# Fixed rotating one-slot pools for the feed-forward hidden tiles, with a new order of the output-side operand places

A Trainium2 kernel in Tile, reviewed for correctness before it was run.

## The reference

~~~python
import math
import jax, jax.numpy as jnp
from jax import lax
import numpy as np
D_MODEL = 1024
BATCH = 1
SEQ = 1024
DEPTH = 1
CHUNK = 64
N_MIXERS = 2
SB_HEADS = 16
SB_HEAD_DIM = D_MODEL // SB_HEADS
Q_BLOCK = 128
LRU_WIDTH = D_MODEL
LRU_BLOCKS = 16
LRU_BLOCK_W = LRU_WIDTH // LRU_BLOCKS
LRU_C = 8.0
CONV_W = 4
D_FF = 2816
NORM_EPS = 1e-6
kernel_name = "macaron_stickbreak_rglru_hybrid"
def rms_norm(x, gain):
    xf = x.astype(jnp.float32)
    y = xf * lax.rsqrt(jnp.mean(xf * xf, axis=-1, keepdims=True) + NORM_EPS)
    return (y * gain.astype(jnp.float32)).astype(x.dtype)
def swiglu(xn, w_in, w_out):
    gate, up = jnp.split(xn @ w_in, 2, axis=-1)
    return (jax.nn.silu(gate) * up) @ w_out
def stick_breaking_attention(xn, w_qkv, q_gain, k_gain, w_o):
    b, s, _ = xn.shape
    qkv = (xn @ w_qkv).reshape(b, s, 3, SB_HEADS, SB_HEAD_DIM)
    q = rms_norm(qkv[:, :, 0], q_gain).astype(jnp.float32).transpose(0, 2, 1, 3)
    k = rms_norm(qkv[:, :, 1], k_gain).astype(jnp.float32).transpose(0, 2, 1, 3)
    v = qkv[:, :, 2].astype(jnp.float32).transpose(0, 2, 1, 3)
    scale = 1.0 / math.sqrt(SB_HEAD_DIM)
    outs = []
    for blk in range(s // Q_BLOCK):
        lo = blk * Q_BLOCK
        hi = lo + Q_BLOCK
        z = jnp.einsum('bhqd,bhkd->bhqk', q[:, :, lo:hi], k[:, :, :hi]) * scale
        t_idx = lo + jnp.arange(Q_BLOCK)[:, None]
        s_idx = jnp.arange(hi)[None, :]
        mask = s_idx < t_idx
        log_beta = jax.nn.log_sigmoid(z)
        log_1m = jnp.where(mask, jax.nn.log_sigmoid(-z), 0.0)
        rev = lax.cumsum(log_1m, axis=3, reverse=True)
        rev_excl = jnp.concatenate([rev[..., 1:], jnp.zeros_like(rev[..., :1])], axis=-1)
        w = jnp.where(mask, jnp.exp(log_beta + rev_excl), 0.0)
        outs.append(jnp.einsum('bhqk,bhkd->bhqd', w, v[:, :, :hi]))
    o = jnp.concatenate(outs, axis=2)
    o = o.transpose(0, 2, 1, 3).reshape(b, s, SB_HEADS * SB_HEAD_DIM).astype(xn.dtype)
    return o @ w_o
def rglru_block(xn, w_in, conv_w, conv_b, w_r, b_r, w_i, b_i, lam, w_o):
    b, s, _ = xn.shape
    xb, yb = jnp.split(xn @ w_in, 2, axis=-1)
    y = jax.nn.gelu(yb, approximate=True)
    xpad = jnp.pad(xb, ((0, 0), (CONV_W - 1, 0), (0, 0)))
    xc = conv_b + sum(conv_w[j] * xpad[:, j:j + s] for j in range(CONV_W))
    xh = xc.reshape(b, s, LRU_BLOCKS, LRU_BLOCK_W)
    r = jax.nn.sigmoid(jnp.einsum('bsnc,ncd->bsnd', xh, w_r).reshape(b, s, LRU_WIDTH) + b_r)
    i = jax.nn.sigmoid(jnp.einsum('bsnc,ncd->bsnd', xh, w_i).reshape(b, s, LRU_WIDTH) + b_i)
    log_a = LRU_C * r.astype(jnp.float32) * jax.nn.log_sigmoid(lam.astype(jnp.float32))
    a = jnp.exp(log_a)
    mult = jnp.sqrt(-jnp.expm1(2.0 * log_a))
    u = mult * (i * xc).astype(jnp.float32)
    def combine(left, right):
        a_l, h_l = left
        a_r, h_r = right
        return a_l * a_r, a_r * h_l + h_r
    _, h = lax.associative_scan(combine, (a, u), axis=1)
    return (h.astype(xn.dtype) * y) @ w_o
def setup_inputs(seed: int = 0) -> dict:
    key = jax.random.key(seed)
    keys = iter(jax.random.split(key, 40))
    def normal(shape, scale):
        return jax.random.normal(next(keys), shape, jnp.float32) * scale
    def gain(n):
        return 1.0 + normal((n,), 0.02)
    def lam_init(n):
        a_c = jax.random.uniform(next(keys), (n,), jnp.float32, 0.9, 0.999)
        a = a_c ** (1.0 / LRU_C)
        return jnp.log(a) - jnp.log1p(-a)
    d, f, w = D_MODEL, D_FF, LRU_WIDTH
    p = {}
    p["x"] = normal((BATCH, SEQ, d), 1.0)
    p["l0_ff1_norm"] = gain(d)
    p["l0_ff1_w_in"] = normal((d, 2 * f), d ** -0.5)
    p["l0_ff1_w_out"] = normal((f, d), f ** -0.5)
    p["l0_mix_norm"] = gain(d)
    p["l0_sb_w_qkv"] = normal((d, 3 * SB_HEADS * SB_HEAD_DIM), d ** -0.5)
    p["l0_sb_q_norm"] = gain(SB_HEAD_DIM)
    p["l0_sb_k_norm"] = gain(SB_HEAD_DIM)
    p["l0_sb_w_o"] = normal((SB_HEADS * SB_HEAD_DIM, d), d ** -0.5)
    p["l0_ff2_norm"] = gain(d)
    p["l0_ff2_w_in"] = normal((d, 2 * f), d ** -0.5)
    p["l0_ff2_w_out"] = normal((f, d), f ** -0.5)
    p["l1_ff1_norm"] = gain(d)
    p["l1_ff1_w_in"] = normal((d, 2 * f), d ** -0.5)
    p["l1_ff1_w_out"] = normal((f, d), f ** -0.5)
    p["l1_mix_norm"] = gain(d)
    p["l1_lru_w_in"] = normal((d, 2 * w), d ** -0.5)
    p["l1_lru_conv_w"] = normal((CONV_W, w), CONV_W ** -0.5)
    p["l1_lru_conv_b"] = normal((w,), 0.01)
    p["l1_lru_w_r"] = normal((LRU_BLOCKS, LRU_BLOCK_W, LRU_BLOCK_W), LRU_BLOCK_W ** -0.5)
    p["l1_lru_b_r"] = normal((w,), 0.01)
    p["l1_lru_w_i"] = normal((LRU_BLOCKS, LRU_BLOCK_W, LRU_BLOCK_W), LRU_BLOCK_W ** -0.5)
    p["l1_lru_b_i"] = normal((w,), 0.01)
    p["l1_lru_lambda"] = lam_init(w)
    p["l1_lru_w_o"] = normal((w, d), w ** -0.5)
    p["l1_ff2_norm"] = gain(d)
    p["l1_ff2_w_in"] = normal((d, 2 * f), d ** -0.5)
    p["l1_ff2_w_out"] = normal((f, d), f ** -0.5)
    return p
def reference(x,
              l0_ff1_norm, l0_ff1_w_in, l0_ff1_w_out,
              l0_mix_norm, l0_sb_w_qkv, l0_sb_q_norm, l0_sb_k_norm, l0_sb_w_o,
              l0_ff2_norm, l0_ff2_w_in, l0_ff2_w_out,
              l1_ff1_norm, l1_ff1_w_in, l1_ff1_w_out,
              l1_mix_norm, l1_lru_w_in, l1_lru_conv_w, l1_lru_conv_b,
              l1_lru_w_r, l1_lru_b_r, l1_lru_w_i, l1_lru_b_i, l1_lru_lambda, l1_lru_w_o,
              l1_ff2_norm, l1_ff2_w_in, l1_ff2_w_out):
    ffn1 = [(l0_ff1_norm, l0_ff1_w_in, l0_ff1_w_out),
            (l1_ff1_norm, l1_ff1_w_in, l1_ff1_w_out)]
    ffn2 = [(l0_ff2_norm, l0_ff2_w_in, l0_ff2_w_out),
            (l1_ff2_norm, l1_ff2_w_in, l1_ff2_w_out)]
    mixers = [(l0_mix_norm, (l0_sb_w_qkv, l0_sb_q_norm, l0_sb_k_norm, l0_sb_w_o)),
              (l1_mix_norm, (l1_lru_w_in, l1_lru_conv_w, l1_lru_conv_b, l1_lru_w_r, l1_lru_b_r,
                             l1_lru_w_i, l1_lru_b_i, l1_lru_lambda, l1_lru_w_o))]
    for layer in range(DEPTH):
        n1, wi1, wo1 = ffn1[layer]
        x = x + 0.5 * swiglu(rms_norm(x, n1), wi1, wo1)
        mix_norm, mix_params = mixers[layer]
        xn = rms_norm(x, mix_norm)
        if layer % N_MIXERS == 0:
            x = x + stick_breaking_attention(xn, *mix_params)
        else:
            x = x + rglru_block(xn, *mix_params)
        n2, wi2, wo2 = ffn2[layer]
        x = x + 0.5 * swiglu(rms_norm(x, n2), wi2, wo2)
    return x
_drawn_inputs = setup_inputs
def setup_inputs(seed=0):
    import zlib
    import numpy as np
    out = dict(_drawn_inputs(seed))
    spreads = {}
    factors = {'l0_ff1_norm': 5.878,
     'l0_mix_norm': 4.449,
     'l0_sb_q_norm': 8.0,
     'l0_sb_k_norm': 8.0,
     'l0_ff2_norm': 8.0}
    for name, (base, spread) in spreads.items():
        noise = np.random.default_rng([zlib.crc32(name.encode()), seed]).standard_normal(out[name].shape)
        drawn = base * np.exp(spread * noise) if base else spread * noise
        out[name] = __import__('jax').numpy.asarray(drawn.astype(out[name].dtype))
    for name, factor in factors.items():
        out[name] = (out[name] * factor).astype(out[name].dtype)
    return out
~~~

## The kernel before

This version passed the check below.

~~~python
from contextlib import ExitStack, contextmanager
from functools import partial
import concourse.bass as bass
import concourse.tile as tile
from concourse import mybir
from concourse._compat import with_exitstack
from concourse.masks import make_identity
F32 = mybir.dt.float32
F32R = mybir.dt.float32r
I32 = mybir.dt.int32
AF = mybir.ActivationFunctionType
ALU = mybir.AluOpType
AX = mybir.AxisListType
PSUM = bass.MemoryType.PSUM
P = 128
T = 1024
D = 1024
F = 2816
H = 16
DH = 64
NT = T // P
KD = D // P
NJ = F // P
NP = H // 2
EPS = 1e-6
NHALF = 512
ORDER = (4, 5, 6, 7, 0, 1, 2, 3)
BANKS = {"bz": 3, "bq": 2, "bt": 2, "bo": 1, "ka": 2, "kc": 2, "kb": 4, "ma": 4, "mb": 4}
ON_POOL = {
    "k1", "last w5", "last w7", "w0", "w4", "w5", "wo0", "wo1", "wo2", "wo3", "wql0", "wql2", "wql3", "xl0",
    "xl2", "xl3", "xl4",
}
FILLS = ({2: 1, 1: 1, 0: 1, 8: 1}, {4: 1, 2: 2, 1: 1})
PLAN = (
    ("prep", 0, 1), ("use", 0, 1), ("prep", 1, 1), ("prep", 0, 0), ("prep", 1, 0), ("use", 0, 0),
    ("use", 1, 1), ("use", 1, 0),
)
PLAN_LAST = PLAN
RAW = 6
RH = 4
U_TILES = 18
PLACES = (0, 1, 2, 3, 9, 10, 11, 12, 4, 13, 14, 15, 5, 6, 7, 8)
IN_TURN = ("ka", "kc", "kb", "ma", "mb")
CHUNK = 256
NQ = NJ // 2
CHUNKS = ((0, 1), (2, 3), (4, 5), (6, 7), (8, 9), (10,))
SEVEN = (
    (5, "ma", True, (((0, 0), -1), ((0, 1), 1))),
    (1, "mb", True, (((0, 0), 1), ((1, 1), 1))),
    (4, "ma", True, (((1, 0), 1),)),
    (3, "mb", True, (((0, 1), 1), ((1, 1), 1))),
    (7, "ma", False, (((0, 0), 1),)),
    (2, "mb", True, (((1, 0), 1), ((1, 1), -1))),
    (6, "ma", True, (((1, 1), 1),)),
)
EARLY_CHUNKS = 3
BY_BLOCK = 3
SOON = 40
ON_POOL_H = {2: (1,), 6: (1, 3, 5)}
W_OF = {
    1: ((0, 0), (1, 1), "add"), 2: ((0, 0),), 3: ((0, 1), (1, 1), "subtract"), 4: ((1, 0), (0, 0), "subtract"),
    5: ((1, 1),), 6: ((0, 0), (0, 1), "add"), 7: ((1, 0), (1, 1), "add"),
}
H_OF = {
    1: ((0, 0), (1, 1), "add"), 2: ((0, 1), (1, 1), "add"), 3: ((0, 0),), 4: ((1, 1),), 5: ((0, 0), (1, 0), "add"),
    6: ((0, 1), (0, 0), "subtract"), 7: ((1, 0), (1, 1), "subtract"),
}
OFF = {"w": 0, "v": 20, "p": 60, "e": 0, "g": 5}
LAG = 1
SHARE = 7
EARLY = ("bq",)
ROUND = ("bq", "bt", "bq", "bt", "bo")
@with_exitstack
def macaron_kernel(ctx, tc, x, g1, w1_in, w1_out, gm, w_qkv, gq, gk, w_o, g2, w2_in, w2_out, out):
    nc = tc.nc
    act, dve, pool_e, pe, sp = nc.scalar, nc.vector, nc.gpsimd, nc.tensor, nc.sync
    cpool = ctx.enter_context(tc.tile_pool(name="cpool", bufs=1))
    dram = ctx.enter_context(tc.tile_pool(name="dram", bufs=1, space=bass.MemoryType.DRAM))
    turn = [0]
    place = {"u": 0, "rp": 0, "raw": 0, "rh": 0}
    def lane(name):
        return pool_e if name in ON_POOL else dve
    @contextmanager
    def pools(*names, side=None):
        with ExitStack() as s:
            yield {n: s.enter_context(tc.tile_pool(name=n, bufs=2, side=side, reuse_waits="tile")) for n in names}
    psum = []
    @contextmanager
    def banks(name):
        with tc.tile_pool(name=name, bufs=1, space=PSUM, reuse_waits="tile") as p:
            psum.append((p, {}))
            yield
            psum.pop()
    @contextmanager
    def sooner(n):
        n = min(n, tc.cur_priority)
        tc.cur_priority -= n
        yield
        tc.cur_priority += n
    def bank(tag):
        p, used = psum[-1]
        if tag not in IN_TURN:
            return p.tile([P, NHALF], F32, name=tag, bufs=BANKS[tag])
        i = used[tag] = (used.get(tag, -1) + 1) % BANKS[tag]
        return p.tile([P, NHALF], F32, name=f"{tag}{i}", bufs=1)
    def any_bank(tags=ROUND):
        turn[0] += 1
        return bank(tags[turn[0] % len(tags)])
    ident = cpool.tile([P, P], F32, name="ident")
    make_identity(nc, ident)
    below = cpool.tile([P, 16], F32, name="below")
    xh = cpool.tile([P, KD, T], F32R, name="xh")
    xl = cpool.tile([P, KD, T], F32R, name="xl")
    above = cpool.tile([P, 112], F32, name="above")
    pool_e.memset(below, 0.0)
    pool_e.memset(above, 0.0)
    x_keep = [dram.tile([T, D], F32, name=f"x_keep{i}") for i in range(2)]
    o_keep = dram.tile([NP * P, T], F32, name="o_keep")
    def split(raw, hi, lo, engine=None):
        act.activation(hi, raw, AF.Copy)
        (engine or dve).tensor_tensor(lo, raw, hi.bitcast(F32), op=ALU.subtract)
    def rsqrt(pool, ss, inv_n):
        shape = list(ss.shape)
        a = pool.tile(shape, F32, name="rs_a")
        ha = pool.tile(shape, F32, name="rs_ha")
        u = pool.tile(shape, F32, name="rs_u")
        y = pool.tile(shape, F32, name="rs_y")
        dve.tensor_scalar(a, ss, inv_n, EPS, op0=ALU.mult, op1=ALU.add)
        dve.tensor_scalar(y.bitcast(I32), a.bitcast(I32), -0.5, -550020641.0, op0=ALU.mult, op1=ALU.add)
        dve.tensor_scalar(ha, a, 0.5, None, op0=ALU.mult)
        for _ in range(3):
            dve.tensor_tensor(u, y, ha, op=ALU.mult)
            dve.tensor_tensor(u, u, y, op=ALU.mult)
            dve.scalar_tensor_tensor(out=y, in0=u, scalar=1.5, in1=y, op0=ALU.subtract, op1=ALU.mult)
        return y
    def load_gain(pl, g):
        t = pl["xs"].tile([P, D], F32, name="gain", bufs=1)
        sp.dma_start(t, g.broadcast_to([P, D]))
        return t
    HALVES = [slice(c * NHALF, (c + 1) * NHALF) for c in range(2)]
    def rows(tb):
        return slice(tb * P, (tb + 1) * P)
    def squares(pl, row, tbs, ss, halves=(0, 1)):
        for i, tb in enumerate(tbs):
            for h in halves:
                junk = pl["hs"].tile([P, NHALF], F32, name="hs", bufs=1)
                act.activation(junk, row(tb, h), AF.Square, accum_out=ss[:, i, h : h + 1])
    def norm(pl, row, tbs, gain, ss=None):
        n = len(tbs)
        if ss is None:
            ss = pl["xs"].tile([P, n, 2], F32, name="ss")
            squares(pl, row, tbs, ss)
        st = pl["xs"].tile([P, n], F32, name="st")
        dve.tensor_tensor(st, ss[:, :, 0], ss[:, :, 1], op=ALU.add)
        r = rsqrt(pl["xs"], st, 1.0 / D)
        turns = []
        for i, tb in enumerate(tbs):
            xs = pl["xs"].tile([P, D], F32, name="xs")
            for h in range(2):
                dve.scalar_tensor_tensor(
                    out=xs[:, HALVES[h]], in0=row(tb, h), scalar=r[:, i : i + 1], in1=gain[:, HALVES[h]],
                    op0=ALU.mult, op1=ALU.mult,
                )
            turns.append(partial(turned, xs, tb))
        return turns
    def turned(xs, tb, bk, tl=None):
        for d in range(2):
            tp = bank(bk)
            for k in range(4):
                pe.transpose(tp[:, k * P : (k + 1) * P], xs[:, (4 * d + k) * P : (4 * d + k + 1) * P], ident)
            dst = (slice(None), slice(4 * d, 4 * d + 4), slice(tb * P, (tb + 1) * P))
            tp = tp.rearrange("p (k c) -> p k c", c=P)
            split(tp, xh[dst], xl[dst])
            if tl is None:
                continue
            q = (slice(None), slice(None), slice(tb % 4 * P, (tb % 4 + 1) * P))
            t1, t2, t3, t4 = (t[q] for t in tl)
            if tb >= 4:
                act.activation(t4 if d else t1, tp, AF.Copy)
            elif d == 0:
                act.activation(t3, tp, AF.Copy)
                dve.tensor_tensor(t1, tp, t1, op=ALU.subtract)
            else:
                dve.tensor_tensor(t3, tp, t3, op=ALU.subtract)
                dve.tensor_tensor(t2, tp, t1, op=ALU.subtract)
                pool_e.tensor_tensor(t4, t4, t2, op=ALU.subtract)
    def mm3(dst, pairs, start=True, stop=True, onto=False):
        n = len(pairs)
        for i, ((ah, al), (bh, bl)) in enumerate(pairs):
            pe.matmul(dst, ah, bh, start=start and i == 0, stop=False, skip_group_check=onto)
            pe.matmul(dst, ah, bl, start=False, stop=False, skip_group_check=onto)
            pe.matmul(dst, al, bh, start=False, stop=stop and i == n - 1, skip_group_check=onto)
    def mixed(pl):
        return [pl[f"tl{i}"].tile([P, 4, NHALF], F32, name=f"tl{i}", bufs=1) for i in range(4)]
    def in_turn(pl, name, n, shape, dt):
        i = place[name] % n
        place[name] += 1
        return pl[f"{name}{i}"].tile(shape, dt, name=name, bufs=1)
    def raw_tile(pl):
        return in_turn(pl, "raw", RAW, [P, D], F32)
    def stream(pl, w_in, q, part):
        c0 = part * F + q * 2 * P
        halves = []
        for d in range(2):
            raw = raw_tile(pl).rearrange("p (k c) -> p k c", k=4)
            sp.dma_start(
                raw, w_in[d * NHALF : (d + 1) * NHALF, c0 : c0 + 2 * P].rearrange("(k p) c -> p k c", p=P)
            )
            halves.append(raw)
        return halves
    def columns(raw, j):
        return raw[:, :, j * P : (j + 1) * P]
    def operand_raw(pl, w_out, keep, m, c):
        qs = CHUNKS[c]
        n = len(qs)
        w_q = w_out.rearrange("(q j p) c -> p q j c", j=2, p=P)
        parts = []
        for j, h in W_OF[m][:2]:
            parts.append(raw_tile(pl).rearrange("p (q c) -> p q c", q=2)[:, :n])
            sp.dma_start(parts[-1], w_q[:, qs[0] : qs[0] + n, j, HALVES[h]])
        h = in_turn(pl, "rh", RH, [P, D], F32) if "rh0" in pl else raw_tile(pl)
        parts.append(h.rearrange("p (q c) -> p q c", q=2)[:, :n])
        sp.dma_start(parts[-1], keep[m][c])
        return parts
    def u_tile(pl):
        return in_turn(pl, "u", U_TILES, [P, 4, P], F32R)
    def small(pl, name):
        return pl[name].tile([P, NHALF], F32, name=name, bufs={"s": 5, "sf": 4, "g": 5, "h": 8}[name])
    def unit(pl, src, engine):
        hi, lo = u_tile(pl), u_tile(pl)
        split(src, hi, lo, engine)
        return hi, lo
    T0, T1 = HALVES[1], HALVES[0]
    def first_pair(pl, raws, turns):
        place["u"] = 0
        us = {
            (j, part): [unit(pl, columns(raws[part][d], j), pool_e) for d in range(2)]
            for j in range(2)
            for part in range(2)
        }
        turns = list(turns)
        hb = {}
        for t, c in ((0, T0), (1, T1)):
            ps = {key: bank("ka" if key[1] == 0 else "kc") for key in us}
            for c0 in range(0, NHALF, CHUNK):
                cc = slice(c.start + c0, c.start + c0 + CHUNK)
                for key, w in us.items():
                    if key == (1, 1) and turns:
                        turns.pop(0)()
                    mm3(
                        ps[key][:, c0 : c0 + CHUNK],
                        [
                            ((w[k // 4][0][:, k % 4], w[k // 4][1][:, k % 4]), (xh[:, k, cc], xl[:, k, cc]))
                            for k in range(KD)
                        ],
                    )
            for j in range(2):
                g, h = small(pl, "h"), small(pl, "h")
                act.activation(g, ps[j, 0], AF.Silu)
                dve.tensor_tensor(h, ps[j, 1], g, op=ALU.mult)
                hb[j, t] = h
        return hb
    def ffn_in(pl, w_in, keep, tl, hb, right, last):
        def put(q, hb):
            c = next(i for i, qs in enumerate(CHUNKS) if q in qs)
            for m in (3, 4, 1, 2, 6, 5, 7):
                of = H_OF[m]
                src = hb[of[0]]
                if len(of) == 3:
                    src = small(pl, "h")
                    dve.tensor_tensor(src, hb[of[0]], hb[of[1]], op=getattr(ALU, of[2]))
                sp.dma_start(keep[m][c][:, q - CHUNKS[c][0], :], src)
        parts = []
        for i in (0, 1, 3):
            hi, lo = (pl[f"t{i}{n}"].tile([P, 4, NHALF], F32R, name=f"t{i}{n}", bufs=1) for n in "hl")
            for k in (slice(0, 2), slice(2, 4)):
                split(tl[i][:, k], hi[:, k], lo[:, k])
            parts.append([(hi[:, k], lo[:, k]) for k in range(4)])
        split(tl[2], xh[:, 0:4, T1], xl[:, 0:4, T1])
        right.close()
        def quarter(d, c):
            return [(xh[:, 4 * d + k, c], xl[:, 4 * d + k, c]) for k in range(4)]
        b11, b21, b22 = quarter(0, T0), quarter(1, T0), quarter(1, T1)
        t1, t2, t4 = parts
        t3 = quarter(0, T1)
        def prepare(raw):
            a11, a12, a21, a22 = (columns(raw[d], j) for j in range(2) for d in range(2))
            f = {}
            us = {}
            def mix(n, x, y, op):
                f[n] = small(pl, "sf").rearrange("p (k c) -> p k c", c=P)
                dve.tensor_tensor(f[n], x, y, op=op)
            us["a11"] = unit(pl, a11, pool_e)
            mix("s1", a21, a22, ALU.add)
            us["s1"] = unit(pl, f["s1"], pool_e)
            mix("s2", f["s1"], a11, ALU.subtract)
            us["a12"] = unit(pl, a12, pool_e)
            us["s2"] = unit(pl, f["s2"], pool_e)
            mix("s4", a12, f["s2"], ALU.subtract)
            us["s4"] = unit(pl, f["s4"], pool_e)
            mix("s3", a11, a21, ALU.subtract)
            us["s3"] = unit(pl, f["s3"], pool_e)
            us["a22"] = unit(pl, a22, pool_e)
            return us
        def product(b, w, xs, fresh):
            mm3(b, [((w[0][:, k], w[1][:, k]), xs[k]) for k in range(4)], start=fresh, onto=not fresh)
        def seven(us, result):
            def copy(b):
                s = small(pl, "s")
                act.activation(s, b, AF.Copy)
                return s
            def out(j, t, b, s):
                dve.tensor_tensor(result(j, t), b, s, op=ALU.add)
            a, c = bank("ka"), bank("kc")
            product(a, us["a11"], b11, True)
            s1 = copy(a)
            product(c, us["s1"], t1, True)
            s5 = copy(c)
            b = bank("kb")
            product(b, us["a12"], b21, True)
            out(0, 0, b, s1)
            product(a, us["s2"], t2, False)
            s2 = copy(a)
            product(c, us["s4"], b22, False)
            out(0, 1, c, s2)
            product(a, us["s3"], t3, False)
            s3 = copy(a)
            out(1, 1, a, s5)
            b = bank("kb")
            product(b, us["a22"], t4, True)
            out(1, 0, b, s3)
        more = ExitStack()
        pl = pl | more.enter_context(pools("sf", "s", "g", side="right"))
        before = hb
        for q in range(1, NQ):
            gs, hb = {}, {}
            def gate(j, t):
                gs[j, t] = small(pl, "g")
                return gs[j, t]
            def up(j, t):
                hb[j, t] = small(pl, "h")
                return hb[j, t]
            with sooner(SOON if q == 1 else 0):
                us = prepare(stream(pl, w_in, q, 0))
            seven(us, gate)
            if q == 1:
                put(0, before)
            for g in gs.values():
                act.activation(g, g, AF.Silu)
            us = prepare(stream(pl, w_in, q, 1))
            if q == NQ - 1:
                last()
            seven(us, up)
            for k, h in hb.items():
                pool_e.tensor_tensor(h, h, gs[k], op=ALU.mult)
            put(q, hb)
        more.close()
    def ffn_out(pl, w_out, keep, x_from, ahead, at):
        place["rp"] = 0
        x_sb = [pl[f"x{h}"].tile([P, NT, NHALF], F32, name=f"x{h}", bufs=1) for h in range(2)]
        def room(n):
            i = PLACES[place["rp"] % len(PLACES)]
            place["rp"] += 1
            return pl[f"rp{i}"].tile([P, 2, NHALF], F32R, name="rp", bufs=1)[:, :n]
        def operands(m, c):
            n = len(CHUNKS[c])
            *w, h = ahead.pop((m, c), None) or operand_raw(pl, w_out, keep, m, c)
            if len(w) == 2:
                dve.tensor_tensor(w[0], w[0], w[1], op=getattr(ALU, W_OF[m][2]))
            wh, wl, hh, hl = (room(n) for _ in range(4))
            split(w[0], wh, wl, pool_e)
            split(h, hh, hl, pool_e if c in ON_POOL_H.get(m, ()) else dve)
            return (wh, wl), (hh, hl)
        def load(th, h):
            for tb in range(4 * (1 - th), 4 * (1 - th) + 4):
                sp.dma_start(x_sb[h][:, tb, :], x_from[rows(tb), HALVES[h]])
        open_banks = {}
        loaded = set()
        for m, tag, fresh, goes in SEVEN:
            last = m == SEVEN[-1][0]
            if fresh:
                open_banks[tag] = [bank(tag) for _ in range(4)]
            bs = open_banks[tag]
            ops = [operands(m, c) for c in range(len(CHUNKS))]
            for (th, h), _ in goes:
                if (th, h) not in loaded:
                    load(th, h)
                    loaded.add((th, h))
            def add(ts, cs):
                for c in cs:
                    (wh, wl), (hh, hl) = ops[c]
                    for i, q in enumerate(CHUNKS[c]):
                        for t in ts:
                            s = slice(t * P, (t + 1) * P)
                            mm3(
                                bs[t], [((hh[:, i, s], hl[:, i, s]), (wh[:, i], wl[:, i]))],
                                fresh and q == 0, q == NQ - 1, not fresh,
                            )
            n = len(CHUNKS) - BY_BLOCK if last else len(CHUNKS)
            for c in range(n):
                add(range(4), [c])
                at(x_sb, m, c)
            for t in range(4):
                add([t], range(n, len(CHUNKS)))
                for (th, h), sign in goes:
                    xc = x_sb[h][:, 4 * (1 - th) + t, :]
                    dve.scalar_tensor_tensor(
                        out=xc, in0=bs[t], scalar=0.5 * sign, in1=xc, op0=ALU.mult, op1=ALU.add
                    )
                if last:
                    at(x_sb, m, f"block {t}")
            at(x_sb, m, "end")
    def keeps(name):
        return {
            m: [dram.tile([P, len(qs), NHALF], F32, name=f"{name}_{m}_{c}") for c, qs in enumerate(CHUNKS)]
            for m in range(1, 8)
        }
    STREAM = (*(f"u{i}" for i in range(U_TILES)), "h")
    SECOND = (*(f"rh{i}" for i in range(RH)), *(f"rp{i}" for i in range(len(PLACES))), "x0", "x1")
    RAWS = [f"raw{i}" for i in range(RAW)]
    MIXED = [f"tl{i}" for i in (0, 1, 3, 2)]
    SPLIT = [f"t{i}{n}" for i in (0, 1, 3) for n in "hl"]
    def early(pl, w_out, keep, ahead):
        for c in range(EARLY_CHUNKS):
            m = SEVEN[0][0]
            ahead[m, c] = operand_raw(pl, w_out, keep, m, c)
    keep = keeps("k1")
    pending = []
    with pools(*RAWS) as pr:
        ops = {}
        right = ExitStack()
        tl = mixed(right.enter_context(pools(*MIXED, side="right")))
        with banks("ps1"), pools(*STREAM) as pa:
            with pools("x") as px, pools("xs", "hs", side="right") as pl:
                rows_of = {}
                def load_x(tbs):
                    for tb in tbs:
                        rows_of[tb] = px["x"].tile([P, D], F32, name="x", bufs=NT)
                        sp.dma_start(rows_of[tb], x[rows(tb), :])
                def normed(tbs):
                    pending.extend(norm(pl, lambda tb, h: rows_of[tb][:, HALVES[h]], tbs, gain))
                def turn_rows(tbs):
                    while pending:
                        pending.pop(0)("kb", tl)
                    if tbs:
                        normed(tbs)
                load_x(ORDER[:2])
                gain = load_gain(pl, g1)
                ahead = [stream(pr, w1_in, 0, 0)]
                load_x(ORDER[2:4])
                ahead.append(stream(pr, w1_in, 0, 1))
                load_x(ORDER[4:])
                normed(ORDER[:2])
                turn_rows(ORDER[2:4])
                hb = first_pair(
                    pa | pr, ahead, [lambda i=i: turn_rows(ORDER[i : i + 2]) for i in (4, 6, 8)]
                )
            with pools(*SPLIT) as pt:
                ffn_in(pa | pr | pt, w1_in, keep, tl, hb, right, lambda: early(pr, w1_out, keep, ops))
        norms = ExitStack()
        pn = norms.enter_context(pools("xs", "hs", side="right"))
        with banks("ps2"), pools(*SECOND) as pl:
            gain_m = load_gain(pn, gm)
            half = pn["xs"].tile([P, 4, 2], F32, name="half", bufs=1)
            def at(x_sb, m, where):
                def row(tb, h):
                    return x_sb[h][:, tb, :]
                def store(tbs, hs):
                    for tb in tbs:
                        for h in hs:
                            sp.dma_start(x_keep[0][rows(tb), HALVES[h]], row(tb, h))
                def turn_rows(bk, n):
                    for _ in range(n):
                        pending.pop(0)(bk)
                if (m, where) == (7, "end"):
                    pending.extend(norm(pn, row, (4, 5), gain_m))
                    store((4, 5, 6, 7), (0, 1))
                elif (m, where) == (2, 3):
                    turn_rows("ma", 2)
                elif (m, where) == (2, "end"):
                    squares(pn, row, range(4), half, (0,))
                    pending.extend(norm(pn, row, (6, 7), gain_m))
                    store(range(4), (0,))
                elif (m, where) == (6, 2):
                    turn_rows("mb", 2)
                elif m == 6 and str(where).startswith("block"):
                    t = int(where[-1])
                    if len(pending) == 2:
                        turn_rows("mb", 1)
                    squares(pn, row, (t,), half[:, t : t + 1], (1,))
                    pending.extend(norm(pn, row, (t,), gain_m, half[:, t : t + 1]))
                    store((t,), (1,))
            ffn_out(pl | pr, w1_out, keep, x, ops, at)
    on_banks = ExitStack()
    on_banks.enter_context(banks("psa"))
    with pools(
        "raw_qkv", "wq1", "wq0", "wq2", "qk1", "qk0", "vst0", "sq", "vst1", "st1", "st0", "om", "w", "first", "th", "o"
    ) as pl:
        first = pl["first"].tile([P, T], F32, name="first", bufs=1)
        pool_e.memset(first, 0.0)
        dve.tensor_copy(first[:, :P], ident)
        g_sb = []
        for nm, src in (("gq", gq), ("gk", gk)):
            t = cpool.tile([P, 1], F32, name=nm + "_sb")
            sp.dma_start(t, src)
            g_sb.append(t)
        def qkv_weights(p):
            wh, wl = {}, {}
            for k0 in (4, 0) if p == 0 else (0, 4):
                wq = pl[f"wq{(2 * p + k0 // 4) % 3}"]
                h_ = wq.tile([P, 4, 3 * P], F32R, name="wqh", bufs=1)
                l_ = wq.tile([P, 4, 3 * P], F32R, name="wql", bufs=1)
                for k in range(k0, k0 + 4, 2):
                    raw = pl["raw_qkv"].tile([P, 2, 3, P], F32, name="raw_qkv")
                    src = w_qkv[k * P : (k + 2) * P, :].rearrange("(k p) (a c) -> p k a c", p=P, a=3)
                    for i in range(2):
                        sp.dma_start(raw[:, i], src[:, i, :, p * P : (p + 1) * P])
                    ks = slice(k - k0, k - k0 + 2)
                    raw = raw.rearrange("p k a c -> p k (a c)")
                    split(raw, h_[:, ks], l_[:, ks], lane(f"wql{k // 2}") if p else pool_e)
                for k in range(4):
                    wh[k0 + k], wl[k0 + k] = h_[:, k, :], l_[:, k, :]
            return wh, wl
        def qkv(p, state):
            wh, wl = qkv_weights(p)
            vst = state["v"] = pl[f"vst{p % 2}"].tile([P, NT, 4, DH], F32R, name="vst", bufs=1)
            for half in (1, 0):
                b4 = range(half * 4, half * 4 + 4)
                qk = pl[f"qk{half}"].tile([P, 4, 6, DH], F32, name=f"qk{half}", bufs=1)
                state["qk", half] = qk
                ssq = pl["sq"].tile([P, 4, 4], F32, name="ssq")
                for i, tb in enumerate(b4):
                    ps = bank("bq" if p else "bz")[:, : 3 * P]
                    t = rows(tb)
                    mm3(ps, [((xh[:, k, t], xl[:, k, t]), (wh[k], wl[k])) for k in range(KD)])
                    with sooner(OFF["e"]):
                        sq = pl["sq"].tile([P, 4, DH], F32, name="sq")
                        act.activation(qk[:, i, 0:2].rearrange("p a b -> p (a b)"), ps[:, :P], AF.Copy)
                        pk = ps[:, P : 2 * P].rearrange("p (a b) -> p a b", b=DH)
                        pk = pk.unsqueeze(2).to_broadcast([P, 2, 2, DH])
                        act.activation(qk[:, i, 2:6].rearrange("p (a c) b -> p a c b", c=2), pk, AF.Copy)
                        act.activation(sq.rearrange("p a b -> p (a b)"), ps[:, : 2 * P], AF.Square)
                        pv = ps[:, 2 * P :].rearrange("p (a b) -> p a b", b=DH)
                        vh = vst[:, tb, 0:4:3, :]
                        act.activation(vh, pv, AF.Copy)
                        dve.tensor_tensor(vst[:, tb, 1:3, :], pv, vh.bitcast(F32), op=ALU.subtract)
                        dve.tensor_reduce(out=ssq[:, i, :], in_=sq, axis=AX.X, op=ALU.add)
                        if i == 3:
                            r = rsqrt(pl["sq"], ssq.rearrange("p a b -> p (a b)"), 1.0 / DH)
                            r = r.rearrange("p (a b) -> p a b", b=4)
                            qv = qk[:, :, 0:2, :]
                            rq = r[:, :, 0:2].unsqueeze(3).to_broadcast([P, 4, 2, DH])
                            lane(f"q{half}").tensor_tensor(qv, qv, rq, op=ALU.mult)
                            for hd in range(2):
                                kv = qk[:, :, 2 + 2 * hd : 4 + 2 * hd, :].rearrange("p a c b -> p a (c b)")
                                rk = r[:, :, 2 + hd : 3 + hd].to_broadcast([P, 4, P])
                                lane(f"k{half}").tensor_tensor(kv, kv, rk, op=ALU.mult)
                    yield
        def prep(hd, half, state):
            qk = state["qk", half]
            def turn(a0):
                tp = bank("bz")
                for i in range(4):
                    src = qk[:, i, a0 : a0 + 2, :].rearrange("p a b -> p (a b)")
                    pe.transpose(tp[:, i * P : (i + 1) * P], src, ident)
                return tp
            def parts(tp, g, hi, lo):
                act.activation(hi, tp, AF.Copy, scale=g)
                dve.scalar_tensor_tensor(out=lo, in0=tp, scalar=g, in1=hi.bitcast(F32), op0=ALU.mult, op1=ALU.subtract)
            if hd == 0:
                tp = turn(0)
                for i in range(2):
                    own, other = slice(i * DH, (i + 1) * DH), slice((1 - i) * DH, (2 - i) * DH)
                    q_s = state["q", i, half] = pl[f"st{half}"].tile([P, NHALF], F32R, name=f"q_s{half}")
                    parts(tp[own], g_sb[0][own], q_s[own], q_s[other])
            kh_s = pl[f"st{half}"].tile([P, NHALF], F32R, name=f"kh_s{half}")
            kl_s = pl[f"st{half}"].tile([P, NHALF], F32R, name=f"kl_s{half}")
            state["k", hd, half] = kh_s, kl_s
            parts(turn(2 + 2 * hd), g_sb[1], kh_s, kl_s)
        def weights(state, hd, half, fill):
            w = []
            for tb in range(half * 4, half * 4 + 4):
                with sooner(OFF["w"]):
                    L = T - tb * P
                    wt = pl["w"].tile([P, L], F32, name=f"w{tb}", bufs=1)
                    om = pl["om"].tile([P, T], F32, name="om")
                    q = state["q", hd, half][:, (tb % 4) * P : (tb % 4 + 1) * P]
                    for kb in range(half, 2):
                        s0 = max(tb * P, kb * NHALF)
                        n = (kb + 1) * NHALF - s0
                        c0 = s0 - tb * P
                        off = P if n == P else 0
                        z = bank("bz")
                        keys = slice(s0 - off - kb * NHALF, NHALF)
                        pe.matmul(z[:, : off + n], q, state["k", hd, kb][0][:, keys], start=True, stop=False)
                        pe.matmul(z[:, : off + n], q, state["k", hd, kb][1][:, keys], start=False, stop=True)
                        act.activation(om[:, c0 : c0 + n], z[:, off : off + n], AF.Sigmoid, scale=-0.125)
                        act.activation(wt[:, c0 : c0 + n], z[:, off : off + n], AF.Sigmoid, scale=0.125)
                    pool_e.memset(wt[:, 0:1], 0.0)
                    dve.tensor_tensor_scan(om[:, :L], om[:, :L], first[:, :L], initial=0.0, op0=ALU.mult, op1=ALU.max)
                    lane(f"{state['last']}w{tb}").tensor_tensor(wt[:, 1:], wt[:, 1:], om[:, : L - 1], op=ALU.mult)
                    w.append(wt)
                fill(hd, tb)
            return w
        def values(state, p, hd, half, w):
            own = slice(hd * DH, (hd + 1) * DH)
            other = slice((1 - hd) * DH, (2 - hd) * DH)
            tb0 = half * 4
            if hd == 0:
                state["o", half] = pl["o"].tile([P, NHALF], F32, name=f"o{half}", bufs=1)
            o = state["o", half]
            with sooner(OFF["v"]):
                ot = bank("bo")
                for sb in range(NT - 1, tb0 - 1, -1):
                    n_tb = min(4, sb - tb0 + 1)
                    n = n_tb * P
                    tp = bank("bt")
                    for i in range(n_tb):
                        c = (sb - tb0 - i) * P
                        pe.transpose(tp[:, i * P : (i + 1) * P], w[i][:, c : c + P], ident)
                    th = pl["th"].tile([P, NHALF], F32R, name="th")
                    tl = pl["th"].tile([P, NHALF], F32R, name="tl")
                    if n_tb == 1:
                        pool_e.memset(th[:, P : 2 * P].bitcast(F32), 0.0)
                        pool_e.memset(tl[:, P : 2 * P].bitcast(F32), 0.0)
                    split(tp[:, :n], th[:, :n], tl[:, :n])
                    n = max(n, 2 * P)
                    vv = state["v"][:, sb, 2 * hd : 2 * hd + 2, :].rearrange("p a b -> p (a b)")
                    pe.matmul(ot[:, :n], vv, th[:, :n], start=sb == NT - 1, stop=False)
                    pe.matmul(ot[:, :n], vv, tl[:, :n], start=False, stop=sb == tb0)
                tmp = pl["o"].tile([P, NHALF], F32, name="o_tmp", bufs=1)
                act.activation(tmp[own, :], ot[other, :], AF.Copy)
                dve.tensor_tensor(o[own, :], ot[own, :], tmp[own, :], op=ALU.add)
            if hd == 1 and p < NP - 2:
                sp.dma_start(o_keep[rows(p), HALVES[half]], o)
            elif hd == 1:
                split(o, xh[:, p, HALVES[half]], xl[:, p, HALVES[half]])
        states = [{"last": "last " if p == NP - 1 else ""} for p in range(NP)]
        steps = [qkv(p, states[p]) for p in range(NP)]
        for _ in steps[0]:
            if pending:
                pending.pop(0)("bt")
        norms.close()
        late = []
        for p in range(NP):
            def fill(hd, tb):
                if p + 1 < NP:
                    for _ in range(FILLS[hd].get(tb, 0)):
                        next(steps[p + 1], None)
            for what, hd, half in PLAN if p < NP - 1 else PLAN_LAST:
                if what == "prep":
                    with sooner(OFF["p"]):
                        prep(hd, half, states[p])
                    continue
                w = weights(states[p], hd, half, fill)
                late.append((states[p], p, hd, half, w))
                if len(late) > LAG:
                    values(*late.pop(0))
                fill(hd, 8 + half)
            if p + 1 < NP:
                for _ in steps[p + 1]:
                    pass
        for a in late:
            values(*a)
    right = ExitStack()
    tl = mixed(right.enter_context(pools(*MIXED, side="right")))
    keep = keeps("k2")
    after = ExitStack()
    pr = after.enter_context(pools(*RAWS))
    pn = norms.enter_context(pools("xs", "hs", side="right"))
    with pools("pb", "pa", "x0", "pc", "x1") as pl:
        pl = pl | pr | pn
        x_sb = [pl[f"x{h}"].tile([P, NT, NHALF], F32, name=f"x{h}", bufs=1) for h in range(2)]
        def out_weights(c, k, name):
            raw = raw_tile(pl)
            sp.dma_start(
                raw.rearrange("p (k c) -> p k c", k=2),
                w_o[k * P : (k + 2) * P, c].rearrange("(k p) c -> p k c", p=P),
            )
            h_, l_ = (pl[name].tile([P, D], F32R, name=name, bufs=4) for _ in range(2))
            split(raw, h_, l_, lane(f"wo{k // 2}") if c is HALVES[0] else dve)
            return [(h_[:, s], l_[:, s]) for s in HALVES]
        def project(tb, ks, h, tags):
            o = any_bank(tags)
            t = rows(tb)
            mm3(o, [((xh[:, k, t], xl[:, k, t]), wo[k]) for k in ks])
            dve.tensor_tensor(x_sb[h][:, tb, :], o, x_sb[h][:, tb, :], op=ALU.add)
        wo = []
        for k in range(0, NP, 2):
            wo += out_weights(HALVES[0], k, "pa" if k < 4 else "pb")
            for i in range(k, min(k + 2, NP - 2)):
                ro = raw_tile(pl)
                sp.dma_start(ro, o_keep[rows(i), :])
                split(ro, xh[:, i, :], xl[:, i, :], lane(f"xl{i}"))
        for tb in ORDER:
            sp.dma_start(x_sb[0][:, tb, :], x_keep[0][rows(tb), HALVES[0]])
        with sooner(OFF["g"]):
            for tb in ORDER:
                project(tb, range(SHARE), 0, EARLY)
        for tb in ORDER:
            sp.dma_start(x_sb[1][:, tb, :], x_keep[0][rows(tb), HALVES[1]])
        gain = load_gain(pl, g2)
        for tb in ORDER:
            project(tb, range(SHARE, NP), 0, ROUND)
        wo = []
        for k in range(0, NP, 2):
            wo += out_weights(HALVES[1], k, "pc" if k < 4 else "pa")
        ahead = [stream(pr, w2_in, 0, part) for part in range(2)]
        for i, tb in enumerate(ORDER):
            project(tb, range(NP), 1, ("bt",))
            while pending:
                pending.pop(0)("bq", tl)
            for h, c in enumerate(HALVES):
                sp.dma_start(x_keep[1][rows(tb), c], x_sb[h][:, tb, :])
            if i % 2:
                pending.extend(norm(pl, lambda tb, h: x_sb[h][:, tb, :], ORDER[i - 1 : i + 1], gain))
    on_banks.close()
    def turn_rest():
        while pending:
            pending.pop(0)("kb", tl)
        norms.close()
    ops = {}
    with banks("ps3"), pools(*STREAM) as pa:
        hb = first_pair(pa | pr, ahead, [turn_rest])
        with pools(*SPLIT) as pt:
            ffn_in(pa | pr | pt, w2_in, keep, tl, hb, right, lambda: early(pr, w2_out, keep, ops))
    with banks("ps4"), pools(*SECOND) as pl:
        def at(x_sb, m, where):
            tbs, hs = (), ()
            if (m, where) == (7, "end"):
                tbs, hs = (4, 5, 6, 7), (0, 1)
            elif (m, where) == (2, "end"):
                tbs, hs = range(4), (0,)
            elif m == 6 and str(where).startswith("block"):
                tbs, hs = (int(where[-1]),), (1,)
            for tb in tbs:
                for h in hs:
                    sp.dma_start(out[rows(tb), HALVES[h]], x_sb[h][:, tb, :])
        ffn_out(pl | pr, w2_out, keep, x_keep[1], ops, at)
    after.close()
def kernel(**inputs):
    import numpy as np
    import concourse.bacc as bacc
    from concourse.bass_utils import run_bass_kernel_spmd
    def row(g):
        return np.asarray(g).reshape(1, D)
    def twice(g):
        return np.ascontiguousarray(np.concatenate([g, g]).reshape(P, 1))
    arrays = {
        "x": np.ascontiguousarray(np.asarray(inputs["x"])[0, ::-1]),
        "g1": row(inputs["l0_ff1_norm"]),
        "w1_in": inputs["l0_ff1_w_in"],
        "w1_out": inputs["l0_ff1_w_out"],
        "gm": row(inputs["l0_mix_norm"]),
        "w_qkv": inputs["l0_sb_w_qkv"],
        "gq": twice(inputs["l0_sb_q_norm"]),
        "gk": twice(inputs["l0_sb_k_norm"]),
        "w_o": inputs["l0_sb_w_o"],
        "g2": row(inputs["l0_ff2_norm"]),
        "w2_in": inputs["l0_ff2_w_in"],
        "w2_out": inputs["l0_ff2_w_out"],
    }
    arrays = {k: np.ascontiguousarray(v) for k, v in arrays.items()}
    nc = bacc.Bacc("TRN2", target_bir_lowering=False, num_devices=1, dynamic_dma_scratch_size=2048)
    aps = {
        k: nc.dram_tensor(k, v.shape, mybir.dt.from_np(v.dtype), kind="ExternalInput").ap()
        for k, v in arrays.items()
    }
    aps["out"] = nc.dram_tensor("out", (T, D), F32, kind="ExternalOutput").ap()
    with tile.TileContext(nc) as tc:
        macaron_kernel(tc, **aps)
    r = run_bass_kernel_spmd(nc, [arrays], core_ids=[0])
    return np.ascontiguousarray(r.results[0]["out"][::-1])[None]
~~~

## The change

The hidden tiles of the feed-forward input stage used to share one pool with eight slots under one tag. They now take turns over eight one-slot pools, `h0` to `h7`, through `in_turn`, as the `u`, `raw` and `rh` tiles already do. Each hidden tile thus has a known address, and later pools that reuse that memory wait only for particular tiles. The last four `rp` places are reordered to match the order in which the memory beneath them comes free.

~~~diff
--- before.py
+++ after.py
@@ -37,10 +37,11 @@
 )
 PLAN_LAST = PLAN
 RAW = 6
 RH = 4
+H_TILES = 8
 U_TILES = 18
-PLACES = (0, 1, 2, 3, 9, 10, 11, 12, 4, 13, 14, 15, 5, 6, 7, 8)
+PLACES = (0, 1, 2, 3, 9, 10, 11, 12, 4, 13, 14, 15, 6, 7, 5, 8)
 IN_TURN = ("ka", "kc", "kb", "ma", "mb")
 CHUNK = 256
 NQ = NJ // 2
 CHUNKS = ((0, 1), (2, 3), (4, 5), (6, 7), (8, 9), (10,))
@@ -76,9 +77,9 @@
     act, dve, pool_e, pe, sp = nc.scalar, nc.vector, nc.gpsimd, nc.tensor, nc.sync
     cpool = ctx.enter_context(tc.tile_pool(name="cpool", bufs=1))
     dram = ctx.enter_context(tc.tile_pool(name="dram", bufs=1, space=bass.MemoryType.DRAM))
     turn = [0]
-    place = {"u": 0, "rp": 0, "raw": 0, "rh": 0}
+    place = {"u": 0, "rp": 0, "raw": 0, "rh": 0, "h": 0}
     def lane(name):
         return pool_e if name in ON_POOL else dve
     @contextmanager
     def pools(*names, side=None):
@@ -224,16 +225,18 @@
         return parts
     def u_tile(pl):
         return in_turn(pl, "u", U_TILES, [P, 4, P], F32R)
     def small(pl, name):
-        return pl[name].tile([P, NHALF], F32, name=name, bufs={"s": 5, "sf": 4, "g": 5, "h": 8}[name])
+        if name == "h":
+            return in_turn(pl, "h", H_TILES, [P, NHALF], F32)
+        return pl[name].tile([P, NHALF], F32, name=name, bufs={"s": 5, "sf": 4, "g": 5}[name])
     def unit(pl, src, engine):
         hi, lo = u_tile(pl), u_tile(pl)
         split(src, hi, lo, engine)
         return hi, lo
     T0, T1 = HALVES[1], HALVES[0]
     def first_pair(pl, raws, turns):
-        place["u"] = 0
+        place["u"] = place["h"] = 0
         us = {
             (j, part): [unit(pl, columns(raws[part][d], j), pool_e) for d in range(2)]
             for j in range(2)
             for part in range(2)
@@ -414,9 +417,9 @@
         return {
             m: [dram.tile([P, len(qs), NHALF], F32, name=f"{name}_{m}_{c}") for c, qs in enumerate(CHUNKS)]
             for m in range(1, 8)
         }
-    STREAM = (*(f"u{i}" for i in range(U_TILES)), "h")
+    STREAM = (*(f"u{i}" for i in range(U_TILES)), *(f"h{i}" for i in range(H_TILES)))
     SECOND = (*(f"rh{i}" for i in range(RH)), *(f"rp{i}" for i in range(len(PLACES))), "x0", "x1")
     RAWS = [f"raw{i}" for i in range(RAW)]
     MIXED = [f"tl{i}" for i in (0, 1, 3, 2)]
     SPLIT = [f"t{i}{n}" for i in (0, 1, 3) for n in "hl"]
~~~

## The check

The check is the build for the chip, then a run in the instruction-level simulator with its race detector on. The run must end, and the outputs must be finite and agree with the reference within bounds. The ways it can end:

A. it passes
B. a data race: two accesses to the same memory (SBUF, PSUM or DRAM) that nothing orders, a PSUM bank conflict among them
C. a semaphore race: a wait that different increments can meet, or an increment or clear that is not ordered with a wait and can change what the wait sees
D. deadlock or hang: instructions wait on each other for ever, whether the build finds the cycle, the simulator stops, or the run times out
E. NaN or inf turns up in an output or on the way
F. wrong values: finite, but they differ from the reference by more than the check allows
G. a read of memory that was never written or still holds another tile's data, or an access out of bounds
H. the build refuses the kernel: no space, an operand or instruction that the hardware rules do not allow, or a check of the builder such as low-precision accumulation
I. the chip stops the program with an error

## The review, before the run

**Unchanged matters.** The arithmetic, matmul flags, PSUM banks, DMA shapes and dtypes are the same as before. Eight tiles of [128, 512] fp32 still take 16 KiB per partition, so space is not the issue.

**Pool lookup.** `STREAM` now names `h0`..`h7`. Both callers pass `pa | pr` or a superset, and `place` has an `"h"` key. Every `small(pl, "h")` call therefore finds its pool.

**`PLACES`.** The new tuple is still a permutation of 0..15. Each `operands` call still takes four consecutive entries, and the last group is {6, 7, 5, 8} instead of {5, 6, 7, 8}. The reuse distance stays at 16 tiles, so this is safe.

**Hidden tiles, the doubtful place.** Before, a new `h` tile could take any of eight slots that was free. Now the n-th request must take pool n mod 8, which has one slot. Every request therefore needs the tile eight requests earlier to be finished.

`first_pair` sets `place["h"] = 0` and runs `g, h = small(pl, "h"), small(pl, "h")` for t = 0, 1 and j = 0, 1:
- t=0, j=0: g in h0, `hb[0,0]` in h1
- t=0, j=1: g in h2, `hb[1,0]` in h3
- t=1, j=0: g in h4, `hb[0,1]` in h5
- t=1, j=1: g in h6, `hb[1,1]` in h7

The g tiles die at once. The four `hb` tiles, in the odd pools, live on until `put(0, before)`. In between, `prepare` uses `sf` and `seven(us, gate)` uses `s` and `g`, so the counter stands at 8 when `put` begins.

`put` walks `(3, 4, 1, 2, 6, 5, 7)`. Products 3 and 4 store an `hb` tile directly. The others request a tile:
- m=1: request 8, h0, whose old g is dead. Fine.
- m=2: request 9, h1, which holds `hb[0,0]`. That tile is still to be read by m=6 and m=5.
- m=6: request 10, h2, free.
- m=5: request 11, h3, which holds `hb[1,0]`. `H_OF[5]` is `((0, 0), (1, 0), "add")`.
- m=7: request 12, h4, free.

For m=5, `dve.tensor_tensor(src, hb[of[0]], hb[of[1]], ...)` reads `hb[1,0]` from h3 and is also the first write of the new h3 tile. The new tile gets its slot only when `hb[1,0]` is released. That release waits for every reader, and this instruction is one of them. m=7 reads `hb[1,0]` as well.

m=2 is then stuck too, because h1 is freed only after m=5 has read `hb[0,0]`. Reordering ready work could lift m=6 over m=2, but nothing can separate m=5 from itself. The cycle sits in both feed-forward blocks and does not depend on timing.

The old code had room here. Four slots held `hb`, and four were free for m=1, 2, 6 and 5. m=7 reused whichever slot came free first.

**Later trips.** For q ≥ 1 the counter advances nine: four from `up`, five from `put`. Only m=7 comes back to a slot of the same trip, that of `hb[0,0]`, whose readers (3, 1, 6, 5) all precede it. Those trips would be safe. The fault belongs to the q = 0 trip, where the g tiles interleave with the `hb` tiles.

**Races and stale reads.** Tile orders accesses to each slot, and no semaphore is written by hand. If the wait were somehow skipped, m=2 would overwrite `hb[0,0]` before m=6 reads it, so a refused stale read is the distant alternative.

**Least trust:** `src = small(pl, "h")` inside `put` for q = 0, at m=5 and m=2. The builder should find no schedulable instruction and report a slot deadlock.

Chances: A 5%, B 1%, C 0.5%, D 89%, E 0.5%, F 1%, G 2%, H 1%, I 0%.

Forecast: D

## The result

The version deadlocked.

~~~text
DeadlockException: Deadlock detected!
Tile h_1187 (needed by I-1188, InstTensorTensor from kernel.py::274) is waiting for a slot of tag 'h' (without tag= or offset=, a tile's tag is its name) of pool 'h3' (bufs=1); all of that tag's slots are held by h_733.
Tile h_1181 (needed by I-1182, InstTensorTensor from kernel.py::274) is waiting for a slot of tag 'h' (without tag= or offset=, a tile's tag is its name) of pool 'h1' (bufs=1); all of that tag's slots are held by h_729.
Tile raw_2138 (needed by I-2139, InstDMACopy from kernel.py::207) is waiting for a slot of tag 'raw' (without tag= or offset=, a tile's tag is its name) of pool 'raw1' (bufs=1); all of that tag's slots are held by raw_1677.
Tile raw_2301 (needed by I-2302, InstDMACopy from kernel.py::207) is waiting for a slot of tag 'raw' (without tag= or offset=, a tile's tag is its name) of pool 'raw2' (bufs=1); all of that tag's slots are held by raw_1823.
Tile h_1280 (needed by I-1281, InstTensorTensor from kernel.py::316) is waiting for a slot of tag 'h' (without tag= or offset=, a tile's tag is its name) of pool 'h5' (bufs=1); all of that tag's slots are held by h_971.
Tile raw_2303 (needed by I-2304, InstDMACopy from kernel.py::207) is waiting for a slot of tag 'raw' (without tag= or offset=, a tile's tag is its name) of pool 'raw3' (bufs=1); all of that tag's slots are held by raw_1825.
Tile u_1691 (needed by I-1693, InstActivation from kernel.py::121) is waiting for a slot of tag 'u' (without tag= or offset=, a tile's tag is its name) of pool 'u4' (bufs=1); all of that tag's slots are held by u_1514.
Tile h_1324 (needed by I-1325, InstTensorTensor from kernel.py::316) is waiting for a slot of tag 'h' (without tag= or offset=, a tile's tag is its name) of pool 'h7' (bufs=1); all of that tag's slots are held by h_975.
Tile raw_2449 (needed by I-2450, InstDMACopy from kernel.py::207) is waiting for a slot of tag 'raw' (without tag= or offset=, a tile's tag is its name) of pool 'raw4' (bufs=1); all of that tag's slots are held by raw_1988.
Tile u_1711 (needed by I-1713, InstActivation from kernel.py::121) is waiting for a slot of tag 'u' (without tag= or offset=, a tile's tag is its name) of pool 'u12' (bufs=1); all of that tag's slots are held by u_1536.
Tile u_1701 (needed by I-1703, InstActivation from kernel.py::121) is waiting for a slot of tag 'u' (without tag= or offset=, a tile's tag is its name) of pool
  line 773, in kernel: with tile.TileContext(nc) as tc:
~~~

## The repair

A later version passed the same check. Against the failing version:

~~~diff
--- before.py
+++ after.py
@@ -40,7 +40,7 @@
 RH = 4
 H_TILES = 8
 U_TILES = 18
-PLACES = (0, 1, 2, 3, 9, 10, 11, 12, 4, 13, 14, 15, 6, 7, 5, 8)
+PLACES = (0, 1, 2, 3, 9, 10, 11, 12, 4, 13, 14, 15, 8, 5, 7, 6)
 IN_TURN = ("ka", "kc", "kb", "ma", "mb")
 CHUNK = 256
 NQ = NJ // 2
@@ -258,7 +258,8 @@
                         ],
                     )
             for j in range(2):
-                g, h = small(pl, "h"), small(pl, "h")
+                h = small(pl, "h")
+                g = pl[f"h{place['h'] + 3}"].tile([P, NHALF], F32, name="h", bufs=1)
                 act.activation(g, ps[j, 0], AF.Silu)
                 dve.tensor_tensor(h, ps[j, 1], g, op=ALU.mult)
                 hb[j, t] = h
~~~

## Which parts matter

Each of these was run through the same check:

- only the part of the repair at lines 43 to 43 (from `PLACES = (0, 1, 2, 3, 9, 10, 11, 12, 4, 13, 14, 15, 6, 7, 5, 8)`) of the failing version: deadlocked, as before
- only the part of the repair at lines 261 to 261 (from `g, h = small(pl, "h"), small(pl, "h")`) of the failing version: passed the check

## Why

**The lines.** The change moved the `h` tiles from one tag with eight slots to eight one-slot pools taken in rotation: `return in_turn(pl, "h", H_TILES, [P, NHALF], F32)`. A request can then no longer take whichever slot is free. It takes pool n mod 8, even if the tile there is still wanted.

`first_pair` takes eight tiles with `g, h = small(pl, "h"), small(pl, "h")`. The short-lived `g` tiles land in h0, h2, h4 and h6. The surviving tiles land in the odd pools: `hb[0,0]` in h1, `hb[1,0]` in h3, `hb[0,1]` in h5 and `hb[1,1]` in h7. These four must live until `put(0, before)`.

**The cycle.** In code order the holders come first: they are written in `first_pair`. The waiters come later, in `put` for q = 0, which walks `(3, 4, 1, 2, 6, 5, 7)` and asks for a tile at m = 1, 2, 6, 5 and 7. These are requests 8 to 12, so h0, h1, h2, h3 and h4.

- m = 5 gets h3, held by `hb[1,0]`. `H_OF[5]` is `((0, 0), (1, 0), "add")`, so the instruction that would first write the new tile also reads the old one. m = 7 reads the old tile after it. h3 cannot be released before its own waiter has run.
- m = 2 gets h1, held by `hb[0,0]`, which m = 6 and m = 5 still have to read. It waits behind m = 5.

**The message.** Counted down from the printed repair hunk, line 274 is the `tensor_tensor` in `put`. The first entry waits for `h3`, held by h_733; the second waits for `h1`, held by h_729. The holders' numbers are four apart, as two tiles and two instructions per `j` would give. The waiters' numbers, 1181 and 1187, are six apart. At a tile, an instruction and a store per step, that leaves room for exactly m = 6 between m = 2 and m = 5.

Line 316 is the `tensor_tensor` in `out`. After `put` the counter stands at 13, so `seven(us, up)` for q = 1 asks for h5, h6, h7 and h0. h5 holds `hb[0,1]` and h7 holds `hb[1,1]`, both still to be read by the stuck m = 2. These fit the entries for `h5` and `h7`. The `raw` and `u` entries fit a backlog of later weight tiles behind this; the part run shows that they are not separate faults.

**The repair.** Line 261 decides: alone it passed, and `PLACES` alone deadlocked as before. `h = small(pl, "h")` now advances the counter only for the surviving tiles, which take h0 to h3. `g` is taken directly from `pl[f"h{place['h'] + 3}"]`; the counter has just become 1 to 4, so `g` lands in h4 to h7. In `put` the counter starts at 4, and m = 1, 2, 6 and 5 get h4 to h7, whose `g` tiles are dead. m = 7 gets h0, that is `hb[0,0]`, whose readers 3, 1, 6 and 5 all come earlier. The wait can now be met, so this is a cure and not a silenced check. It relies on `first_pair` resetting the counter to 0.

The `PLACES` line has nothing to do with the deadlock. The passing part run kept the failing version's order.

**Not settled.** The message is cut off. It does not show whether m = 2 alone, without m = 5, would have stopped the build, nor does its printed part identify the second feed-forward block, which runs the same code.

## On a chip

The build stopped, so there was no program to run on a chip. The objection is not a formality, though: by the code, m = 5 would have to wait for its own completion, and if the wait were dropped, m = 2 and m = 5 would overwrite `hb[0,0]` and `hb[1,0]` before later products read them. This rests on the code and the message; nothing shown ran it on hardware.

## The review in hindsight

The review was right in both letter and place. The deciding step was to write out the pool number of every request in `first_pair`, carry the counter on to 8, and lay it against the order in `put`. That gave "m=5: request 11, h3, which holds `hb[1,0]`", and then the observation that "this instruction is one of them" among the readers the release must wait for.

The message bears this out: its first two entries are the predicted pools, h3 and h1, at the `tensor_tensor` of `put` that the review quotes. The review also called m = 6 free to run; no entry in the printed part contradicts that.

It placed the fault in the interleaving of `g` and `hb` in the q = 0 trip and judged the later trips safe. The repair at line 261 changes exactly that interleaving and leaves the order of requests in the later trips alone, and by itself it passed. Its judgement that the `PLACES` reorder was harmless is also supported, since line 261 alone passed with that order in place. No real flaw shows.

## What to carry to other kernels

When a tag with n interchangeable slots becomes n one-slot pools taken in turn, enough total slots no longer suffices: request k needs the tile of request k − n to be finished. Write out the pool number of every request, the first trip included, and check that the old tile's last reader can run before the new tile's first writer. An instruction that reads the old tile and first writes its successor in the same one-slot pool waits for itself. Where long-lived and short-lived tiles share a rotation, grouping the long-lived ones can cure it, as the passing part run shows.
